# A change to a kernel

A Trainium2 kernel in raw Bass. Each change is traced through the code before it is run; then its result is given, and at the end why.

## The inputs

From the reference program:

~~~python
D_MODEL = 1024
BATCH = 1
SEQ = 256
DEPTH = 2
DEC_BATCH = 8
DEC_SEQ = 8
PAST_LEN = 2048
PAGE_SIZE = 128
BRANCH_W = D_MODEL // 2
H_A = 4
DH_A = BRANCH_W // H_A
H_B = 4
DH_B = BRANCH_W // H_B
H_C = 4
DH_C = BRANCH_W // H_C
W_D = BRANCH_W
CONV_W = 3
N_BRANCH = 4
D_FF = 4 * D_MODEL
CHUNK = 64
ROPE_BASE = 10000.0
LN_EPS = 1e-5
NEG_BIG = -1e30
GATE_CLAMP = 1.0 - 1e-6
ALPHA = (2 * DEPTH) ** 0.25
BETA = (8 * DEPTH) ** -0.25
SPLIT_SIZES = (BRANCH_W,) * 4 + (H_A, H_A) + (BRANCH_W,) * 4 + (BRANCH_W,) * 4 + (BRANCH_W,) * 3
P_IN = 15 * BRANCH_W + 2 * H_A
kernel_name = 'hybrid_mlstm_ret_hgrn2_conv_step'
_drawn_inputs = setup_inputs
def setup_inputs(seed: int = 0) -> dict:
    key = jax.random.key(seed)
    ks = jax.random.split(key, 32)
    f32 = jnp.float32
    nrm = lambda k, s: jax.random.normal(k, s, f32)
    return {
        'x_prompt': nrm(ks[0], (BATCH, SEQ, D_MODEL)),
        'x_sample': nrm(ks[1], (DEC_BATCH, DEC_SEQ, D_MODEL)),
        'state_mlstm_C': 0.5 * nrm(ks[2], (DEPTH, DEC_BATCH, H_A, DH_A, DH_A)),
        'state_mlstm_n': 0.5 * nrm(ks[3], (DEPTH, DEC_BATCH, H_A, DH_A)),
        'state_mlstm_m': 2.0 + nrm(ks[4], (DEPTH, DEC_BATCH, H_A)),
        'state_ret': nrm(ks[5], (DEPTH, DEC_BATCH, H_B, DH_B, DH_B)),
        'state_hgrn': 0.5 * nrm(ks[6], (DEPTH, DEC_BATCH, H_C, DH_C, DH_C)),
        'state_conv': nrm(ks[7], (DEPTH, DEC_BATCH, CONV_W - 1, W_D)),
        'w_in': nrm(ks[8], (DEPTH, D_MODEL, P_IN)) * D_MODEL ** -0.5,
        'b_mlstm_gate': jnp.concatenate([0.1 * nrm(ks[9], (DEPTH, H_A)),
                                         jnp.linspace(3.0, 6.0, H_A, dtype=f32)[None, :] + 0.1 * nrm(ks[10], (DEPTH, H_A))], axis=-1),
        'norm_a': 1.0 + 0.05 * nrm(ks[11], (DEPTH, BRANCH_W)),
        'norm_b': 1.0 + 0.05 * nrm(ks[12], (DEPTH, BRANCH_W)),
        'norm_c': 1.0 + 0.05 * nrm(ks[13], (DEPTH, BRANCH_W)),
        'lb_c': 0.5 * nrm(ks[14], (DEPTH, H_C * DH_C)),
        'conv_w': nrm(ks[15], (DEPTH, CONV_W, W_D)) * CONV_W ** -0.5,
        'w_branch': nrm(ks[16], (DEPTH, N_BRANCH, BRANCH_W, D_MODEL)) * (BRANCH_W ** -0.5 * BETA),
        'w_gate': nrm(ks[17], (DEPTH, D_MODEL, N_BRANCH * D_MODEL)) * D_MODEL ** -0.5,
        'b_gate': 0.1 * nrm(ks[18], (DEPTH, N_BRANCH * D_MODEL)),
        'w_out': nrm(ks[19], (DEPTH, D_MODEL, D_MODEL)) * (D_MODEL ** -0.5 * BETA),
        'ln1_g': 1.0 + 0.05 * nrm(ks[20], (DEPTH, D_MODEL)),
        'ln1_b': 0.02 * nrm(ks[21], (DEPTH, D_MODEL)),
        'ln2_g': 1.0 + 0.05 * nrm(ks[22], (DEPTH, D_MODEL)),
        'ln2_b': 0.02 * nrm(ks[23], (DEPTH, D_MODEL)),
        'w_up': nrm(ks[24], (DEPTH, D_MODEL, D_FF)) * D_MODEL ** -0.5,
        'w_down': nrm(ks[25], (DEPTH, D_FF, D_MODEL)) * (D_FF ** -0.5 * BETA),
    }
def setup_inputs(seed=0):
    import zlib
    import numpy as np
    out = dict(_drawn_inputs(seed))
    spreads = {}
    factors = {'norm_a': 8.0, 'norm_b': 8.0, 'norm_c': 8.0, 'b_gate': 7.052}
    for name, (base, spread) in spreads.items():
        noise = np.random.default_rng([zlib.crc32(name.encode()), seed]).standard_normal(out[name].shape)
        drawn = base * np.exp(spread * noise) if base else spread * noise
        out[name] = __import__('jax').numpy.asarray(drawn.astype(out[name].dtype))
    for name, factor in factors.items():
        out[name] = (out[name] * factor).astype(out[name].dtype)
    return out
~~~

## The kernel

This version passes the check below. Parts that the changes do not touch are left out, as marked.

~~~python
from contextlib import ExitStack
import concourse.bass as bass
from concourse import mybir
ALU = mybir.AluOpType
ACT = mybir.ActivationFunctionType
F32 = mybir.dt.float32
F32R = mybir.dt.float32r
BF16 = mybir.dt.bfloat16
U32 = mybir.dt.uint32
P = 128
DEPTH, SEQ, NB, DS = 2, 256, 8, 8
NS = NB * DS
NQ = 32 // DS
T = SEQ + NS
H = 4
DM = 1024
KD = DM // P
KF = 4 * KD
ALPHA = (2 * DEPTH) ** 0.25
# ... lines 20 to 25 left out
RING = 3
PARTS = 4
BANKS = 3
LEVELS = (4, 8, 16, 32, 64)
PN, PCW, PBG, PLN, PLB = 0, 12, 24, 56, 88
NPAR = 92
# ... lines 32 to 43 left out
    for kind in ("vC", "fC", "qC", "gC", "cD", "xD", "bD", "vA", "qA", "kA", "oA", "ifA"):
# ... lines 45 to 52 left out
    for kind in ("vB", "qB", "kB", "gB"):
# ... lines 54 to 61 left out
SLOTS = slots_of_layer()
NSLOT = len(SLOTS)
# ... lines 64 to 70 left out
    for i, (kind, a, b) in enumerate(SLOTS):
# ... lines 72 to 88 left out
    kind, a, _ = tile
# ... lines 90 to 94 left out
LTILES = tiles_of_layer()
NTILE = len(LTILES)
def freed(engine, n):
    full, rest = divmod(n, NTILE)
    per = sum(frees(t) == engine for t in LTILES)
    return full * per + sum(frees(t) == engine for t in LTILES[:rest])
# ... lines 101 to 132 left out
def schedule_of_layer():
    index = {s: i for i, s in enumerate(SLOTS)}
    last = lambda kind: index[("in", kind, H - 1)]
# ... lines 136 to 146 left out
    before = {index[("gate", "C", 0)]: "C", index[("br", "A", 0)]: "A", index[("br", "B", 0)]: "B"}
# ... lines 148 to 169 left out
    for item in SCHEDULE:
# ... lines 171 to 200 left out
    for item, rows in zip(SCHEDULE, PHASE_TABLE):
# ... lines 202 to 217 left out
    kind, _, b = SLOTS[i]
# ... lines 219 to 221 left out
TILE_SLOT = slot_of_tile()
def ends_norm(i):
    return {("out", KD - 1, 0): 0, ("down", KD - 1, 3): 1}.get(SLOTS[i])
def norm_input(i):
    kind, a, b = SLOTS[i]
    if kind == "out":
        return a, 0
# ... lines 229 to 235 stand in the diff
    with ExitStack() as ctx:
        def sb(name, shape, dt=F32, where=ctx):
# ... lines 238 to 245 stand in the diff
        with ExitStack() as early:
            zc = sb("zc", [P, 4, H, T], F32, early)
            vc = sb("vc", [P, H, 3, P], F32, early)
# ... lines 249 to 258 left out
        mix = sb("mix", [P, KD, T])
# ... lines 260 to 262 left out
        ee = sb("ee", [P, SP4])
# ... lines 264 to 267 left out
        kt = sb("kt", [P, 3, P])
        vw = sb("vw", [P, 2, P])
        pst = sb("pst", [P, 2, P])
        hh = sb("hh", [P, T])
        sq = sb("sq", [P, T])
        rs = sb("rs", [P, T])
        tt = sb("tt", [P, BANKS, T])
# ... lines 275 to 279 left out
        ones = sb("ones", [P, 2, P])
        negb = sb("negb", [P, SP4], BF16)
        idb = sb("idb", [P, P], BF16)
        prm = sb("prm", [P, DEPTH, NPAR])
# ... lines 284 to 292 left out
        cbs = sb("cbs", [P, DEPTH, H, NB, 2])
        cou = sb("cou", [P, H, 1 + NB, 2])
        iff = sb("iff", [P, 3, 2 * H])
# ... lines 296 to 301 stand in the diff
            off, n = CONST_AT[name]
            return con[0:rows, off:off + n]
        ident = c_("ident")
        first_in, const_in, small_in = sem("first_in"), sem("const_in"), sem("small_in")
        x_in = [sem(f"x_in{i}") for i in range(KD // 2)]
        raw_in = [sem(f"raw_in{i}") for i in range(RING)]
        lo_done, slot_done = sem("lo_done"), sem("slot_done")
        hi_done = {"act": sem("hi_done_act"), "dve": sem("hi_done_dve")}
        tile_free = {"act": sem("tile_free_act"), "dve": sem("tile_free_dve")}
        act_part = sem("act_part")
        dve_part = sem("dve_part")
        mix_done = {e: sem(f"mix_done_{e}") for e in ("pe", "act", "dve")}
        setup_dve, setup_act, setup_lb, setup_pool = sem("setup_dve"), sem("setup_act"), sem("setup_lb"), sem("setup_pool")
# ... lines 315 to 322 stand in the diff
        s_in = [sem("s_in0"), sem("s_in1")]
        block = ctx.enter_context(nc.Block())
# ... lines 325 to 339 left out
        def follow(eng, layer, waits):
            for e, count in waits:
# ... lines 342 to 353 stand in the diff
                return
            n = layer * NTILE + last + 1
            for e in ("act", "dve"):
                if freed(e, n):
                    eng.wait_ge(tile_free[e], freed(e, n))
        @block.sync
        def _(sp):
            sp.dma_start(raw[:, 0, :, :], w[0, 0]).then_inc(raw_in[0], 16)
            for i in range(KD // 2):
                sp.dma_start(mix[:, 2 * i:2 * i + 2, :], x[:, 2 * i:2 * i + 2, :]).then_inc(x_in[i], 16)
# ... lines 364 to 366 left out
            sp.dma_start(prm[:, :, :], par).then_inc(first_in, 16)
            for layer in range(DEPTH):
                for i in range(NSLOT):
                    c = layer * NSLOT + i + RING
                    if c < DEPTH * NSLOT:
                        sp.wait_ge(lo_done, c - RING + 1)
                        sp.dma_start(raw[:, c % RING, :, :], w[c // NSLOT, c % NSLOT]).then_inc(raw_in[c % RING], 16)
# ... lines 374 to 376 left out
                    if layer == 0 and i == 1 + PARTS:
                        sp.dma_start(ee[:, :], cst[:, NCONST:NCONST + SP4]).then_inc(const_in, 16)
# ... lines 379 to 401 left out
            for m in range(KD):
                sp.wait_ge(y_ready, m + 1)
                sp.dma_start(y_out[:, m, :], mix[:, m, :]).then_inc(y_sent, 16)
            sp.wait_ge(y_sent, 16 * KD)
            sp.wait_ge(s_out, 32 * DEPTH * HEADS_PER_LAYER)
            sp.wait_ge(small_out, 16 * 3 * DEPTH)
        @block.gpsimd
        def _(pool):
            nc.gpsimd.memset(ones[:, 0, :], 1.0)
            nc.gpsimd.memset(ones[:, 1, :], 1.0 / P)
            nc.gpsimd.memset(pt[:, :, :], 0.0)
# ... lines 413 to 425 stand in the diff
            shift(2 * DEPTH - 1)
        @block.scalar
        def _(act):
            nc.scalar.preload_act_table_set("natural_log_exp_and_others")
            chain = [0]
            def link(ins):
                chain[0] += 1
                ins.then_inc(act_chain, 1)
                act.wait_ge(act_chain, chain[0])
            def split_hi(c):
                if c >= DEPTH * NSLOT or hi_engine(c) != "act":
                    return
                act.wait_ge(raw_in[c % RING], 16 * (c // RING + 1))
                if c >= RING:
                    act.wait_ge(slot_done, c - RING + 1)
                nc.scalar.activation(whi[:, c % RING, :, :], raw[:, c % RING, :, :],
                                     ACT.Copy).then_inc(hi_done["act"], 1)
            def evict(layer, i):
# ... lines 444 to 446 left out
                ps = bank[:, 0:T]
                t = tt[:, g % BANKS, :]
                if kind in ("br", "out", "down") or a == "xD":
                    return
                act.wait_ge(slot_done, layer * NSLOT + TILE_SLOT[i] + 1)
                free = tile_free["act"]
                if kind == "vt":
                    v = va if a == "vA" else vc
# ... lines 455 to 461 stand in the diff
                    if kind == "gate":
                        j = KD * BRANCH[a] + b
                        link(nc.scalar.activation(t, ps, ACT.Abs, bias=prm[:, layer, PBG + j:PBG + j + 1]))
                    else:
                        link(nc.scalar.activation(t, ps, ACT.Abs))
                    link(nc.scalar.activation(t, t, ACT.Exp, scale=-1.0))
                    nc.scalar.activation(t, t, ACT.Ln, bias=1.0).then_inc(act_part, 1)
                elif a[0] == "v":
                    nc.scalar.activation(vf[:, b % 2, :], ps, ACT.Copy).then_inc(free, 1)
                elif a == "ifA":
                    nc.scalar.activation(iff_fm[:, :], bank[0:2 * H, 0:T], ACT.Identity,
                                         bias=bif[:, layer:layer + 1]).then_inc(free, 1)
                elif a in ("qA", "kA", "qB", "kB"):
                    dst = (q_of if a[0] == "q" else k_of)(a[1], b)
                    nc.scalar.activation(dst, ps, ACT.Copy, scale=KSCALE if a[0] == "k" else 1.0).then_inc(free, 1)
                else:
                    nc.scalar.activation(bd[:, b, :], ps, ACT.Copy).then_inc(free, 1)
            def evict_second(layer, i):
# ... lines 480 to 484 left out
                if kind == "gate":
                    act.wait_ge(tile_free["dve"], freed("dve", g + 1))
# ... lines 487 to 490 left out
                if a == "oA":
                    nc.scalar.activation(za[:, 2, b, :], t, ACT.Exp).then_inc(tile_free["act"], 1)
                else:
                    nc.scalar.activation(t, t, ACT.Exp, scale=-1.0 if a == "fC" else 1.0).then_inc(act_part, 1)
            def phase(stage, n, h, k, layer, done):
# ... lines 496 to 522 left out
                elif stage == "num":
# ... lines 524 to 529 left out
                    else:
                        nc.scalar.activation(sq[:, :], xp[3][:, 0:T], ACT.Square)
                        done(nc.scalar.activation(hh[:, :], xp[3][:, 0:T], ACT.Copy))
                elif stage in ("a_sq", "b_mean"):
                    done(nc.scalar.activation(sq[:, :], hh[:, :], ACT.Square))
# ... lines 535 to 566 stand in the diff
            for layer in range(DEPTH):
                tile = 0
                for item, rows in zip(SCHEDULE, PHASE_TABLE):
                    if item[0] == "slot":
                        slot_i = item[1]
# ... lines 572 to 582 left out
                        if layer == 0 and slot_i == H - 1:
                            act.wait_ge(setup_lb, 1)
                            nc.scalar.activation(oml[:, 1, :], oml[:, 0, :], ACT.Exp).then_inc(setup_act, 1)
                            act.wait_ge(setup_dve, 1)
# ... lines 587 to 596 stand in the diff
                            continue
                        follow(act, layer, before)
                        if k == 0:
                            settled(act, layer, *item[1:])
                        phase(*item[1:], k, layer, lambda ins: ins.then_inc(mix_done["act"], 1))
        @block.vector
        def _(dve):
            V = nc.vector
            chain = [0]
            def link(ins):
                chain[0] += 1
                ins.then_inc(dve_chain, 1)
# ... lines 609 to 615 stand in the diff
            V.tensor_tensor(oml[:, 0, :], prm[:, 1, PLB:PLB + H], prm[:, 0, PLB:PLB + H], ALU.subtract).then_inc(setup_lb, 1)
            dve.wait_ge(setup_act, 1)
            link(V.tensor_scalar_add(oml[:, 1, :], oml[:, 1, :], 1.0))
            link(V.reciprocal(oml[:, 1, :], oml[:, 1, :]))
            V.memset(oml[:, 0, :], 1.0).then_inc(setup_dve, 1)
            dve.wait_ge(setup_dve, 1)
            def split_hi(c):
                if c >= DEPTH * NSLOT or hi_engine(c) != "dve":
                    return
                dve.wait_ge(raw_in[c % RING], 16 * (c // RING + 1))
                dve.wait_ge(slot_done, c - RING + 1) if c >= RING else None
                V.tensor_copy(whi[:, c % RING, :, :], raw[:, c % RING, :, :]).then_inc(hi_done["dve"], 1)
            def evict_second(layer, i):
# ... lines 629 to 634 left out
                dve.wait_ge(act_part, act_parts[0])
                if a == "fC":
                    V.tensor_scalar(zc[:, 1, b, :], t, oml[:, layer, b:b + 1], None, ALU.mult).then_inc(tile_free["dve"], 1)
                else:
                    V.tensor_tensor(zc[:, 0 if a == "qC" else 3, b, :], gps[g % BANKS][:, 0:T], t,
                                    ALU.mult).then_inc(tile_free["dve"], 1)
            def evict(layer, i):
                g = layer * NTILE + i
                kind, a, b = LTILES[i]
                if frees(LTILES[i]) != "dve" and not sigmoids(LTILES[i]):
                    return
                ps = gps[g % BANKS][:, 0:T]
# ... lines 647 to 669 stand in the diff
                    V.tensor_tensor(t, ps, t, ALU.subtract).then_inc(free, 1)
                elif kind == "br":
                    if a == "C":
                        V.tensor_tensor(mix[:, b, :], ps, gt[:, b % 4, :], ALU.mult).then_inc(free, 1)
                        return
                    link(V.tensor_tensor(ps, ps, gt[:, b % 4, :], ALU.mult))
                    if a != "B":
                        V.tensor_tensor(mix[:, b, :], ps, mix[:, b, :], ALU.add).then_inc(free, 1)
# ... lines 678 to 680 left out
                    V.tensor_tensor(al[:, b, :], ps, ah[:, b, :].bitcast(F32), ALU.subtract).then_inc(free, 1)
                elif a == "xD":
# ... lines 683 to 685 left out
                    V.tensor_tensor(sample_u(b)[:, :, 2:2 + DS], per_seq(ps[:, SEQ:T]), per_seq(bd[:, b, SEQ:T]),
                                    ALU.mult).then_inc(free, 1)
                elif a == "fC":
                    V.scalar_tensor_tensor(out=t, in0=ps, scalar=0.0, in1=t, op0=ALU.max, op1=ALU.add).then_inc(dve_part, 1)
                else:
                    V.scalar_tensor_tensor(out=t, in0=ps, scalar=0.0, in1=t, op0=ALU.min,
                                           op1=ALU.subtract).then_inc(dve_part, 1)
# ... lines 693 to 731 left out
            def phase(stage, n, h, k, layer, done):
# ... lines 733 to 814 left out
                elif stage in ("num", "a_sq"):
                    if n == "A":
                        ends, mask = (ee[:, 255:256], ee[:, 383:384]), own[:, :]
# ... lines 818 to 820 left out
                    elif n == "B":
                        toend = c_("toend")[:, 2 * h:2 * h + 2]
                        ends, mask = (toend[:, 0:1], toend[:, 1:2]), fade[:, h, :]
                    else:
                        ends, mask = None, same[:, :]
# ... lines 826 to 852 left out
                elif stage == "conv":
# ... lines 854 to 856 left out
                    up, us = ud[:, h, 0:SEQ + 2], sample_u(h)
# ... lines 858 to 868 left out
                elif stage == "d_split":
                    z = slice(2 * h, 2 * h + 2)
                    link(V.tensor_copy(yh[:, Y_PAIR["D"], z, :], bd[:, z, :]))
                    done(V.tensor_tensor(yl[:, Y_PAIR["D"], z, :], bd[:, z, :], yh[:, Y_PAIR["D"], z, :].bitcast(F32),
                                         ALU.subtract))
            def split_y(n, h, y):
# ... lines 875 to 936 stand in the diff
                tile = 0
                for item, rows in zip(SCHEDULE, PHASE_TABLE):
                    if item[0] == "slot":
                        slot_i = item[1]
                        earlier = range(tile - tiles_in(slot_i - 1) if slot_i else 0, tile)
# ... lines 942 to 945 left out
                        for _ in range(tiles_in(item[1])):
                            if frees(LTILES[tile]) == "dve" and LTILES[tile][0] != "gate":
                                n_free = freed("dve", layer * NTILE + tile)
                                if n_free:
                                    dve.wait_ge(tile_free["dve"], n_free)
                            if LTILES[tile][0] == "br":
                                gate = LTILES.index(("gate", *LTILES[tile][1:]))
                                dve.wait_ge(gate_ready, gates_before(layer * NTILE + gate + 1))
# ... lines 954 to 958 left out
                        if layer == 0 and slot_i == 2 * H - 1:
                            dve.wait_ge(const_in, 16 * (PARTS + 1))
                            dve.wait_ge(small_in, 64)
                            each = c_("vmask", NS).rearrange("p (h b) -> p h b", h=H)
                            V.tensor_tensor(same[:, :], c_("seqmask", NS)[:, 0:NQ], c_("seqmask", NS)[:, NQ:NB], ALU.add)
# ... lines 964 to 978 stand in the diff
                            continue
                        follow(dve, layer, before)
                        if k == 0:
                            settled(dve, layer, *item[1:])
                        phase(*item[1:], k, layer, lambda ins: ins.then_inc(mix_done["dve"], 1))
        @block.tensor
        def _(pe):
            M = nc.tensor.matmul
# ... lines 987 to 990 left out
            def tile_bank(layer, i):
                g = layer * NTILE + i
                if g >= BANKS:
                    e = frees(LTILES[(g - BANKS) % NTILE])
                    pe.wait_ge(tile_free[e], freed(e, g - BANKS + 1))
                return gps[g % BANKS]
            def pair(layer, i, tile):
                c = layer * NSLOT + i
# ... lines 999 to 1008 stand in the diff
                                summed = LTILES.index(("br", "B", k))
                                pe.wait_ge(tile_free["dve"], freed("dve", layer * NTILE + summed + 1))
# ... lines 1011 to 1017 stand in the diff
                if turns_values(i):
                    last = turn_values(layer, i, tile)
                last.then_inc(slot_done, 1)
            def turn_values(layer, i, tile):
                bank = tile_bank(layer, tile + 1)
                if layer == 0 and i == 1:
                    pe.wait_ge(first_in, 32)
                pe.wait_ge(tile_free["act"], freed("act", layer * NTILE + tile))
                return turn(bank, vf[:, SLOTS[i - 1][2] % 2, :])
            def slot(layer, i, tile):
# ... lines 1028 to 1031 left out
                if kind == "br":
# ... lines 1033 to 1039 left out
                                         yl[:, pair, k, :], k == 0, k == H - 1)
                    last.then_inc(slot_done, 1)
                    return
# ... lines 1043 to 1050 stand in the diff
                            up = LTILES.index(("up", f, 0))
                            pe.wait_ge(tile_free["dve"], freed("dve", layer * NTILE + up + 1))
                        xhi, xlo = ah[:, f, :], al[:, f, :]
                        first, end = f == 0, f == KF - 1
                    elif kind == "out":
                        xhi, xlo = ah[:, k, :], al[:, k, :]
                        first, end = k == 0, k == KD - 1
# ... lines 1058 to 1083 stand in the diff
                return last
            def scores(bank, n, h):
                q, k = q_of(n, h), k_of(n, h)
                M(bank[:, 0:256], k[:, 0:P], q[:, 0:SEQ], start=True, stop=False, skip_group_check=True)
                M(bank[:, 256:384], k[:, P:SEQ], q[:, P:SEQ], start=False, stop=False, skip_group_check=True)
# ... lines 1089 to 1188 left out
            for layer in range(DEPTH):
                tile = 0
                for item, rows in zip(SCHEDULE, PHASE_TABLE):
                    if item[0] == "slot":
                        slot_i = i = item[1]
                        kind, a, b = SLOTS[i]
                        if paired(i) and (layer or i > 1):
                            pair(layer, i, tile)
# ... lines 1197 to 1206 stand in the diff
                            continue
                        if stages == 0:
                            pe.wait_ge(setup_pool, 1)
# ... lines 1210 to 1214 left out
                        phase(*item[1:], k, layer, rows, lambda ins: ins.then_inc(mix_done["pe"], 1))
# ... lines 1216 to 1273 left out
    for layer in range(DEPTH):
        for i, (kind, p, q) in enumerate(SLOTS):
# ... lines 1276 to 1328 left out
~~~

## The check

Each version is built for the chip and then run in the instruction-level simulator with its race detector on. The run must end, and the outputs must be finite and agree with the reference within bounds. A version can fail by a data race, a semaphore race, a deadlock, NaN or inf, wrong values, a read of memory that it has not written, or a refusal by the build. The simulator fills memory that was never written with NaN and refuses most reads of bytes that still belong to an earlier tile.

## Change 1, to the kernel above

~~~diff
--- before.py
+++ after.py
@@ -229,7 +229,12 @@
     return (a, 1) if kind == "down" and b == 3 else (None, None)
 def paired(i):
     return i == 1 or SLOTS[i] in (("out", 1, 0), ("up", 1, 0))
+def added_before(q):
+    return (2 * KD - 1) * (q // 2) + KD * (q % 2)
+def totals_before(q):
+    return (2 * KD - 5) * (q // 2) + (KD - 2) * (q % 2)
 HALF = KD // 2
+TG = T + 2
 SHIFT_DVE = 3
 HEADS_PER_LAYER = 3 * H
 def trunk(nc, w, x, cst, par, ifb, st, n0, m0, cb, y_out, sp_out, ss_out, n_out, m_out, c_out):
@@ -238,8 +243,8 @@
             return where.enter_context(nc.sbuf_tensor(name, shape, dt))
         def sem(name):
             return ctx.enter_context(nc.semaphore(name))
-        xh = sb("xh", [P, KD, T], F32R)
-        xl = sb("xl", [P, KD, T], F32R)
+        xh = sb("xh", [P, KD, TG], F32R)
+        xl = sb("xl", [P, KD, TG], F32R)
         raw = sb("raw", [P, RING, KD, P])
         whi = sb("whi", [P, RING, KD, P], F32R)
         wlo = sb("wlo", [P, RING, KD, P], F32R)
@@ -296,6 +301,7 @@
         gb = sb("gb", [P, 3, 2 * H])
         af = sb("af", [P, 3, H])
         eps = sb("eps", [P, 1])
+        zg = sb("zg", [P, BANKS, 2])
         gps = [ctx.enter_context(nc.psum_tensor(f"gps{i}", [P, 512], F32)) for i in range(BANKS)]
         xp = [ctx.enter_context(nc.psum_tensor(f"xp{i}", [P, 512], F32)) for i in range(5)]
         def c_(name, rows=P):
@@ -315,8 +321,10 @@
         x_hi, x_lo = sem("x_hi"), sem("x_lo")
         dve_chain, act_chain = sem("dve_chain"), sem("act_chain")
         gate_ready = sem("gate_ready")
-        ln_half, ln_center, ln_sq, ln_sqsum = sem("ln_half"), sem("ln_center"), sem("ln_sq"), sem("ln_sqsum")
-        ln_sum, ln_added = sem("ln_sum"), sem("ln_added")
+        ln_half, ln_sqsum = sem("ln_half"), sem("ln_sqsum")
+        ln_pair, ln_total, ln_added = sem("ln_pair"), sem("ln_total"), sem("ln_added")
+        ln_block, ln_seen = sem("ln_block"), sem("ln_seen")
+        up_fixed = sem("up_fixed")
         ln_mean, ln_shift, ln_shifted = sem("ln_mean"), sem("ln_shift"), sem("ln_shifted")
         ln_var, ln_rstd, ln_scaled, y_ready = sem("ln_var"), sem("ln_rstd"), sem("ln_scaled"), sem("y_ready")
         s_out, small_out, y_sent = sem("s_out"), sem("small_out"), sem("y_sent")
@@ -342,12 +350,16 @@
                 count = layer * PHASES_PER_LAYER[e] + max(count, 0)
                 if count:
                     eng.wait_ge(mix_done[e], count)
-        def centered(eng, layer, which, m):
-            if m <= HALF:
-                eng.wait_ge(ln_center, (HALF + 2) * (2 * layer + which) + m + 1)
-            else:
-                t = LTILES.index(("down", m, 3) if which else ("out", m, 0))
-                eng.wait_ge(tile_free["dve"], freed("dve", layer * NTILE + t + 1))
+        def around(m):
+            return xp[3 + m % 2][:, 0:T]
+        def scaled_square(m):
+            return xp[1 + m % 2][:, 0:T]
+        total = kt[:, :, :].rearrange("p a c -> p (a c)")[:, 0:T]
+        squares_sum = ee[:, 0:T]
+        def gain_of(layer, which, m):
+            return prm[:, layer, PLN + 16 * which + m:PLN + 16 * which + m + 1]
+        def bias_of(layer, which, m):
+            return prm[:, layer, PLN + 16 * which + 8 + m:PLN + 16 * which + 9 + m]
         def settled(eng, layer, stage, n, h):
             last = last_tile_of(stage, n, h)
             if last is None:
@@ -413,13 +425,13 @@
             nc.gpsimd.memset(qw[:, :, NS:], 0.0)
             nc.gpsimd.memset(iff[:, :, :], 0.0).then_inc(setup_pool, 1)
             def shift(q):
-                pool.wait_ge(ln_shift, 2 * q + 1)
+                pool.wait_ge(ln_shift, 2 * q + 2)
+                pool.wait_ge(ln_seen, KD * (q + 1))
                 for m in range(SHIFT_DVE, KD):
-                    pool.wait_ge(ln_sq, KD * q + m + 1)
-                    nc.gpsimd.tensor_tensor(mix[:, m, :], mix[:, m, :], sq[:, :], ALU.subtract).then_inc(ln_shifted, 1)
+                    nc.gpsimd.tensor_tensor(mix[:, m, :], mix[:, m, :], sq[:, :], ALU.add).then_inc(ln_shifted, 1)
             for c in range(DEPTH * NSLOT):
-                if c >= RING and ends_norm((c - RING) % NSLOT) is not None:
-                    shift(2 * ((c - RING) // NSLOT) + ends_norm((c - RING) % NSLOT))
+                if c >= RING and ends_norm((c - RING) % NSLOT) == 1:
+                    shift(2 * ((c - RING) // NSLOT) + 1)
                 pool.wait_ge(hi_done[hi_engine(c)], rounded(hi_engine(c), c + 1))
                 nc.gpsimd.tensor_tensor(wlo[:, c % RING, :, :], raw[:, c % RING, :, :],
                                         whi[:, c % RING, :, :].bitcast(F32), ALU.subtract).then_inc(lo_done, 1)
@@ -455,7 +467,8 @@
                     nc.scalar.activation(v[:, b, 0:2, :], bank[:, 0:2 * P].rearrange("p (a c) -> p a c", a=2), ACT.Copy)
                     nc.scalar.activation(v[0:NS, b, 2, :], bank[0:NS, 2 * P:3 * P], ACT.Copy).then_inc(free, 1)
                 elif kind == "up":
-                    nc.scalar.activation(t, ps, ACT.Relu).then_inc(act_part, 1)
+                    act.wait_ge(up_fixed, KF * layer + a + 1)
+                    nc.scalar.activation(t, ps, ACT.Relu, bias=zg[:, g % BANKS, 1:2]).then_inc(act_part, 1)
                 elif sigmoids(LTILES[i]):
                     if g >= BANKS and gates_before(g - BANKS + 1):
                         act.wait_ge(gate_ready, gates_before(g - BANKS + 1))
@@ -535,32 +548,43 @@
                 elif stage == "fin":
                     link(nc.scalar.activation(rs[:, :], xp[4][:, 0:T], ACT.Ln, scale=1.0 / P, bias=eps[:, 0:1]))
                     done(nc.scalar.activation(rs[:, :], rs[:, :], ACT.Exp, scale=-0.5))
-            def squares(layer, which, m):
-                for j in {HALF: range(3), HALF + 1: range(3, HALF + 2)}.get(m, range(m, m + 1) if m > HALF else ()):
-                    e = KD * (2 * layer + which) + j
-                    centered(act, layer, which, j)
-                    if j >= BANKS:
-                        act.wait_ge(ln_added, (KD - 2) * (2 * layer + which) + max(j - BANKS, 1))
-                    nc.scalar.activation(tt[:, j % BANKS, :], mix[:, j, :], ACT.Square).then_inc(ln_sq, 1)
-            def layer_norm(layer, which):
+            def see_block(layer, which, m):
+                q = 2 * layer + which
+                if m < 2:
+                    act.wait_ge(ln_block, 2 * q + m + 1)
+                else:
+                    i = LTILES.index(("down", m, 3) if which else ("out", m, 0))
+                    act.wait_ge(tile_free["dve"], freed("dve", layer * NTILE + i + 1))
+                if which == 0:
+                    nc.scalar.activation(xh[:, m, 0:T], around(m), ACT.Copy, scale=gain_of(layer, 0, m))
+                if which and m == KD - 1:
+                    nc.scalar.activation(tt[:, 0, :], mix[:, m, :], ACT.Square).then_inc(ln_seen, 1)
+                    return
+                if m > 1:
+                    act.wait_ge(ln_added, added_before(q) + m - 1)
+                nc.scalar.activation(scaled_square(m), around(m), ACT.Square)
+                nc.scalar.activation(mix[:, m, :], around(m), ACT.Copy).then_inc(ln_seen, 1)
+            def statistics(layer, which):
                 q = 2 * layer + which
                 act.wait_ge(ln_mean, q + 1)
-                nc.scalar.activation(sq[:, :], xp[1][:, 0:T], ACT.Copy, scale=1.0 / KD).then_inc(ln_shift, 1)
-                nc.scalar.activation(hh[:, :], xp[1][:, 0:T], ACT.Square, scale=1.0 / KD).then_inc(ln_shift, 1)
+                nc.scalar.activation(hh[:, :], xp[0][:, 0:T], ACT.Square, scale=1.0 / KD).then_inc(ln_shift, 1)
+                nc.scalar.activation(sq[:, :], xp[0][:, 0:T], ACT.Copy, scale=-1.0 / KD).then_inc(ln_shift, 1)
                 act.wait_ge(ln_var, q + 1)
                 link(nc.scalar.activation(rs[:, :], rs[:, :], ACT.Ln, bias=eps[:, 0:1]))
                 nc.scalar.activation(rs[:, :], rs[:, :], ACT.Exp, scale=-0.5).then_inc(ln_rstd, 1)
+            def normalize(layer):
                 for m in range(KD):
-                    act.wait_ge(ln_scaled, KD * q + m + 1)
-                    bias = prm[:, layer, PLN + 16 * which + 8 + m:PLN + 16 * which + 9 + m]
-                    if q == 2 * DEPTH - 1:
-                        nc.scalar.activation(mix[:, m, :], mix[:, m, :], ACT.Identity, bias=bias).then_inc(y_ready, 1)
+                    act.wait_ge(ln_scaled, KD * layer + m + 1)
+                    if layer == DEPTH - 1:
+                        nc.scalar.activation(mix[:, m, :], mix[:, m, :], ACT.Identity,
+                                             bias=bias_of(layer, 1, m)).then_inc(y_ready, 1)
                     else:
-                        nc.scalar.activation(xh[:, m, :], mix[:, m, :], ACT.Identity, bias=bias).then_inc(x_hi, 1)
+                        nc.scalar.activation(xh[:, m, 0:T], mix[:, m, :], ACT.Identity,
+                                             bias=bias_of(layer, 1, m)).then_inc(x_hi, 1)
             split_hi(0)
             for k in range(KD):
                 act.wait_ge(x_in[k // 2], 16)
-                nc.scalar.activation(xh[:, k, :], mix[:, k, :], ACT.Copy).then_inc(x_hi, 1)
+                nc.scalar.activation(xh[:, k, 0:T], mix[:, k, :], ACT.Copy).then_inc(x_hi, 1)
             split_hi(1)
             split_hi(2)
             seconds = [0]
@@ -587,10 +611,13 @@
                         if layer == 0 and slot_i == 3 * H - 1:
                             act.wait_ge(setup_dve, 2)
                         m, which = norm_input(slot_i)
-                        if m is not None:
-                            squares(layer, which, m)
+                        if m is not None and m > 1:
+                            for j in range(3) if m == 2 else (m,):
+                                see_block(layer, which, j)
                         if ends_norm(item[1]) is not None:
-                            layer_norm(layer, ends_norm(item[1]))
+                            statistics(layer, ends_norm(item[1]))
+                        if ends_norm(item[1]) == 1:
+                            normalize(layer)
                         continue
                     for k, (engine, before, _) in enumerate(rows):
                         if engine != "act":
@@ -609,7 +636,7 @@
                 dve.wait_ge(dve_chain, chain[0])
             for k in range(KD):
                 dve.wait_ge(x_hi, k + 1)
-                V.tensor_tensor(xl[:, k, :], mix[:, k, :], xh[:, k, :].bitcast(F32), ALU.subtract).then_inc(x_lo, 1)
+                V.tensor_tensor(xl[:, k, 0:T], mix[:, k, :], xh[:, k, 0:T].bitcast(F32), ALU.subtract).then_inc(x_lo, 1)
             dve.wait_ge(first_in, 32)
             V.tensor_copy(idb[:, :], ident)
             V.memset(eps[:, :], EPS)
@@ -647,23 +674,26 @@
                 t = tt[:, g % BANKS, :]
                 free = tile_free["dve"]
                 if kind in ("out", "down"):
-                    link(V.tensor_tensor(mix[:, a, :], xh[:, a, :].bitcast(F32), xl[:, a, :].bitcast(F32), ALU.add))
-                    if a > HALF:
-                        link(V.scalar_tensor_tensor(out=mix[:, a, :], in0=mix[:, a, :], scalar=ALPHA, in1=hh[:, :],
-                                                    op0=ALU.mult, op1=ALU.subtract))
-                    else:
-                        link(V.tensor_scalar(mix[:, a, :], mix[:, a, :], ALPHA, None, ALU.mult))
-                if kind in ("br", "out", "down") or a == "xD":
+                    evict_block(layer, int(kind == "down"), a, i, ps)
+                    return
+                if kind == "up":
+                    dve.wait_ge(slot_done, layer * NSLOT + TILE_SLOT[i] + 1)
+                    link(V.tensor_copy(zg[:, g % BANKS, :], gps[g % BANKS][:, T:TG]))
+                    link(V.scalar_tensor_tensor(out=ps, in0=sq[:, :], scalar=zg[:, g % BANKS, 0:1], in1=ps,
+                                                op0=ALU.mult, op1=ALU.add))
+                    if a == 0:
+                        dve.wait_ge(ln_rstd, 2 * layer + 1)
+                    V.tensor_tensor(ps, ps, rs[:, :], ALU.mult).then_inc(up_fixed, 1)
+                if kind == "br" or a == "xD":
                     dve.wait_ge(slot_done, layer * NSLOT + TILE_SLOT[i] + 1)
                 else:
                     act_parts[0] += 1
                     dve.wait_ge(act_part, act_parts[0])
                 if kind == "up":
-                    link(V.tensor_tensor(ps, ps, t, ALU.mult))
+                    link(V.scalar_tensor_tensor(out=ps, in0=ps, scalar=zg[:, g % BANKS, 1:2], in1=t,
+                                                op0=ALU.add, op1=ALU.mult))
                     link(V.tensor_copy(ah[:, a, :], ps))
                     V.tensor_tensor(al[:, a, :], ps, ah[:, a, :].bitcast(F32), ALU.subtract).then_inc(free, 1)
-                elif kind in ("out", "down"):
-                    V.tensor_tensor(mix[:, a, :], mix[:, a, :], ps, ALU.add).then_inc(free, 1)
                 elif kind == "gate":
                     j = KD * BRANCH[a] + b
                     link(V.tensor_scalar(ps, ps, prm[:, layer, PBG + j:PBG + j + 1], 0.0, ALU.add, ALU.min))
@@ -875,62 +905,101 @@
                 pair = Y_PAIR[n]
                 link(V.tensor_copy(yh[:, pair, h, :], y))
                 return V.tensor_tensor(yl[:, pair, h, :], y, yh[:, pair, h, :].bitcast(F32), ALU.subtract)
-            def add_block(layer, which, m):
-                total = hh if m < HALF else sq
-                first = m in (1, HALF + 1)
-                ins = V.tensor_tensor(total[:, :], mix[:, m - 1, :] if first else total[:, :], mix[:, m, :], ALU.add)
-                if m in (HALF - 1, KD - 2):
-                    ins.then_inc(ln_sum, 1)
+            def evict_block(layer, which, m, i, ps):
+                q = 2 * layer + which
+                free = tile_free["dve"]
+                mine = mix[:, m, :]
+                if which:
+                    link(V.tensor_tensor(mine, mine, sq[:, :], ALU.add))
+                    link(V.scalar_tensor_tensor(out=mine, in0=mine, scalar=gain_of(layer, 0, m), in1=rs[:, :],
+                                                op0=ALU.mult, op1=ALU.mult))
+                    link(V.tensor_scalar(mine, mine, bias_of(layer, 0, m), ALPHA, ALU.add, ALU.mult))
+                elif m == 0:
+                    ends = prm[:, layer, PLN:PLN + 2 * KD].rearrange("p (a m) -> p m a", a=2)
+                    link(V.tensor_copy(xh[:, :, T:TG], ends))
+                    V.tensor_tensor(xl[:, :, T:TG], ends, xh[:, :, T:TG].bitcast(F32), ALU.subtract)
+                if m == 2:
+                    center_pair(layer, which)
+                if which and m > 1:
+                    link(V.tensor_tensor(mine, mine, hh[:, :], ALU.subtract))
+                dve.wait_ge(slot_done, layer * NSLOT + TILE_SLOT[i] + 1)
+                if not which:
+                    link(V.scalar_tensor_tensor(out=ps, in0=xh[:, m, 0:T].bitcast(F32), scalar=ALPHA, in1=ps,
+                                                op0=ALU.mult, op1=ALU.add))
+                    out = mine if m == 0 else ps
+                    ins = V.scalar_tensor_tensor(out=out, in0=xl[:, m, 0:T].bitcast(F32), scalar=ALPHA, in1=ps,
+                                                 op0=ALU.mult, op1=ALU.add)
+                    if m == 0:
+                        ins.then_inc(free, 1)
+                    else:
+                        link(ins)
+                elif m == 0 or m == KD - 1:
+                    V.tensor_tensor(mine, mine, ps, ALU.add).then_inc(free, 1)
+                elif m == 1:
+                    link(V.tensor_tensor(ps, mine, ps, ALU.add))
+                if m == 1:
+                    V.tensor_tensor(hh[:, :], mix[:, 0, :], ps, ALU.add).then_inc(ln_pair, 1)
+                    V.tensor_copy(mine, ps).then_inc(free, 1)
+                if m == 2:
+                    finish_block(layer, which, 0)
+                if m > 1 and not (which and m == KD - 1):
+                    dve.wait_ge(ln_added, added_before(q) + m - 1)
+                    if which:
+                        V.tensor_tensor(around(m), mine, ps, ALU.add).then_inc(free, 1)
+                    else:
+                        V.tensor_tensor(around(m), ps, hh[:, :], ALU.subtract).then_inc(free, 1)
+                if m == 2 or m > 2 and not which:
+                    finish_block(layer, which, m - 1)
+                if m > 1 and which and m < KD - 1 or not which and m == KD - 1:
+                    dve.wait_ge(free, freed("dve", layer * NTILE + i + 1))
+                    finish_block(layer, which, m)
+            def center_pair(layer, which):
+                q = 2 * layer + which
+                dve.wait_ge(ln_half, q + 1)
+                link(V.tensor_scalar(hh[:, :], xp[0][:, 0:T], 0.5, None, ALU.mult))
+                for j in range(2):
+                    V.scalar_tensor_tensor(out=around(j), in0=xp[0][:, 0:T], scalar=-0.5, in1=mix[:, j, :],
+                                           op0=ALU.mult, op1=ALU.add).then_inc(ln_block, 1)
+            def finish_block(layer, which, j):
+                q = 2 * layer + which
+                dve.wait_ge(ln_seen, KD * q + j + 1)
+                if which == 0:
+                    V.scalar_tensor_tensor(out=xl[:, j, 0:T], in0=around(j), scalar=gain_of(layer, 0, j),
+                                           in1=xh[:, j, 0:T].bitcast(F32), op0=ALU.mult, op1=ALU.subtract).then_inc(x_lo, 1)
+                if j == 2:
+                    V.tensor_copy(total, around(j)).then_inc(ln_total, 1)
+                elif j > 2:
+                    dve.wait_ge(ln_total, totals_before(q) + j - 2)
+                    V.tensor_tensor(total, total, around(j), ALU.add).then_inc(ln_total, 1)
+                if j == 0:
+                    V.tensor_copy(squares_sum, scaled_square(j)).then_inc(ln_added, 1)
                 else:
-                    link(ins)
-            def add_squares(layer, which, blocks_):
-                q = 2 * layer + which
-                for j in blocks_:
-                    dve.wait_ge(ln_sq, KD * q + j + 1)
-                    if j > 1:
-                        dve.wait_ge(ln_added, (KD - 2) * q + j - 1)
-                    V.tensor_tensor(rs[:, :], tt[:, 0, :] if j == 1 else rs[:, :], tt[:, j % BANKS, :],
-                                    ALU.add).then_inc(ln_added, 1)
-            def center(layer, which, m):
-                q = 2 * layer + which
-                if m == HALF:
-                    dve.wait_ge(ln_half, q + 1)
-                    for j in range(HALF + 1):
-                        V.scalar_tensor_tensor(out=mix[:, j, :], in0=xp[0][:, 0:T], scalar=-1.0 / HALF, in1=mix[:, j, :],
-                                               op0=ALU.mult, op1=ALU.add).then_inc(ln_center, 1)
-                    V.tensor_scalar(hh[:, :], xp[0][:, 0:T], 1.0 / HALF, None, ALU.mult).then_inc(ln_center, 1)
-                    dve.wait_ge(ln_center, (HALF + 2) * (q + 1))
-                elif m < KD - 1:
-                    add_block(layer, which, m)
-                    add_squares(layer, which, (1, 2) if m == HALF + 1 else (3, 4, 5))
-                else:
-                    add_squares(layer, which, (6,))
-            def layer_norm(layer, which):
+                    dve.wait_ge(ln_added, added_before(q) + j)
+                    V.tensor_tensor(squares_sum, squares_sum, scaled_square(j), ALU.add).then_inc(ln_added, 1)
+            def statistics(layer, which):
                 q = 2 * layer + which
                 dve.wait_ge(ln_shift, 2 * (q + 1))
                 dve.wait_ge(ln_sqsum, q + 1)
-                V.scalar_tensor_tensor(out=rs[:, :], in0=xp[2][:, 0:T], scalar=1.0 / DM, in1=hh[:, :],
+                V.scalar_tensor_tensor(out=rs[:, :], in0=xp[1][:, 0:T], scalar=1.0 / DM, in1=hh[:, :],
                                        op0=ALU.mult, op1=ALU.subtract).then_inc(ln_var, 1)
+            def normalize(layer):
                 for m in range(SHIFT_DVE):
-                    last = V.tensor_tensor(mix[:, m, :], mix[:, m, :], sq[:, :], ALU.subtract)
+                    last = V.tensor_tensor(mix[:, m, :], mix[:, m, :], sq[:, :], ALU.add)
                 link(last)
-                dve.wait_ge(ln_rstd, q + 1)
-                last = q == 2 * DEPTH - 1
+                dve.wait_ge(ln_rstd, 2 * layer + 2)
                 for m in range(KD):
                     if m >= SHIFT_DVE:
-                        dve.wait_ge(ln_shifted, (KD - SHIFT_DVE) * q + m - SHIFT_DVE + 1)
-                    gain = prm[:, layer, PLN + 16 * which + m:PLN + 16 * which + m + 1]
-                    V.scalar_tensor_tensor(out=mix[:, m, :], in0=mix[:, m, :], scalar=gain, in1=rs[:, :],
+                        dve.wait_ge(ln_shifted, (KD - SHIFT_DVE) * layer + m - SHIFT_DVE + 1)
+                    V.scalar_tensor_tensor(out=mix[:, m, :], in0=mix[:, m, :], scalar=gain_of(layer, 1, m), in1=rs[:, :],
                                            op0=ALU.mult, op1=ALU.mult).then_inc(ln_scaled, 1)
-                    if m and not last:
-                        low_part(layer, which, q, m - 1)
-                if not last:
-                    low_part(layer, which, q, KD - 1)
-            def low_part(layer, which, q, m):
-                bias = prm[:, layer, PLN + 16 * which + 8 + m:PLN + 16 * which + 9 + m]
-                dve.wait_ge(x_hi, KD * (q + 1) + m + 1)
-                V.scalar_tensor_tensor(out=xl[:, m, :], in0=mix[:, m, :], scalar=bias, in1=xh[:, m, :].bitcast(F32),
-                                       op0=ALU.add, op1=ALU.subtract).then_inc(x_lo, 1)
+                    if m and layer < DEPTH - 1:
+                        low_part(layer, m - 1)
+                if layer < DEPTH - 1:
+                    low_part(layer, KD - 1)
+            def low_part(layer, m):
+                dve.wait_ge(x_hi, KD * (layer + 1) + m + 1)
+                V.scalar_tensor_tensor(out=xl[:, m, 0:T], in0=mix[:, m, :], scalar=bias_of(layer, 1, m),
+                                       in1=xh[:, m, 0:T].bitcast(F32), op0=ALU.add, op1=ALU.subtract).then_inc(x_lo, 1)
             act_parts = [0]
             dve.wait_ge(setup_pool, 1)
             for layer in range(DEPTH):
@@ -964,15 +1033,10 @@
                             V.tensor_tensor(fade[:, :, :], each[:, :, 0:NQ], each[:, :, NQ:NB], ALU.add)
                             V.tensor_copy(negb[:, :], ee[:, :]).then_inc(setup_dve, 1)
                             dve.wait_ge(setup_dve, 2)
-                        m, which = norm_input(slot_i)
-                        if m is not None and m:
-                            dve.wait_ge(tile_free["dve"], freed("dve", layer * NTILE + tile))
-                            if m < HALF:
-                                add_block(layer, which, m)
-                            else:
-                                center(layer, which, m)
                         if ends_norm(item[1]) is not None:
-                            layer_norm(layer, ends_norm(item[1]))
+                            statistics(layer, ends_norm(item[1]))
+                        if ends_norm(item[1]) == 1:
+                            normalize(layer)
                         continue
                     for k, (engine, before, _) in enumerate(rows):
                         if engine != "dve":
@@ -999,10 +1063,13 @@
                 pe.wait_ge(lo_done, c + 1)
                 out = [None, None]
                 step = HALF if SLOTS[i][0] == "out" else 1
+                width = TG if SLOTS[i][0] == "up" else T
                 for k0 in range(0, KD, step):
+                    if SLOTS[i][0] == "up" and k0 == KD - 2:
+                        block_sums(layer)
                     for j in range(2):
                         if k0 == 0:
-                            out[j] = tile_bank(layer, tile - 1 + j)[:, 0:T]
+                            out[j] = tile_bank(layer, tile - 1 + j)[:, 0:width]
                         hi, lo = whi[:, (c - 1 + j) % RING], wlo[:, (c - 1 + j) % RING]
                         for k in range(k0, k0 + step):
                             if SLOTS[i][0] == "out":
@@ -1011,7 +1078,7 @@
                                 xhi, xlo = ah[:, k, :], al[:, k, :]
                             else:
                                 pe.wait_ge(x_lo, KD * (2 * layer + (i > 1)) + k + 1)
-                                xhi, xlo = xh[:, k, :], xl[:, k, :]
+                                xhi, xlo = xh[:, k, 0:width], xl[:, k, 0:width]
                             last = dense(out[j], hi[:, k, :], lo[:, k, :], xhi, xlo, k == 0, k == KD - 1)
                         if k == KD - 1 and j == 0:
                             last.then_inc(slot_done, 1)
@@ -1043,8 +1110,11 @@
                 if kind == "down":
                     out = tile_bank(layer, tile)[:, 0:T] if b == 0 else gps[(layer * NTILE + tile) % BANKS][:, 0:T]
                 else:
-                    out = tile_bank(layer, tile)[:, 0:T]
+                    width = TG if kind == "up" else T
+                    out = tile_bank(layer, tile)[:, 0:width]
                 for k in range(KD):
+                    if (kind, a, k) == ("out", 2, 5) or (kind, a, b, k) == ("down", 2, 0, 5):
+                        pair_mean(layer, int(kind == "down"))
                     if kind == "down":
                         f = KD * b + k
                         if a == 0:
@@ -1058,26 +1128,31 @@
                     else:
                         if layer == 0 and i == 0:
                             pe.wait_ge(x_lo, k + 1)
-                        xhi, xlo = xh[:, k, :], xl[:, k, :]
+                        xhi, xlo = xh[:, k, 0:width], xl[:, k, 0:width]
                         first, end = k == 0, k == KD - 1
                     last = dense(out, hi[:, k, :], lo[:, k, :], xhi, xlo, first, end)
                 if turns_values(i):
                     last = turn_values(layer, i, tile)
                 last.then_inc(slot_done, 1)
-            def half_mean(layer, which):
-                q = 2 * layer + which
-                pe.wait_ge(ln_sum, 2 * q + 1)
+            def pair_mean(layer, which):
+                pe.wait_ge(ln_pair, 2 * layer + which + 1)
                 M(xp[0][:, 0:T], ones[:, 1, :], hh[:, :], start=True, stop=True).then_inc(ln_half, 1)
-            def layer_norm(layer, which):
-                q = 2 * layer + which
-                pe.wait_ge(ln_sum, 2 * q + 2)
-                M(xp[1][:, 0:T], ones[:, 1, :], sq[:, :], start=True, stop=False)
-                centered(pe, layer, which, KD - 1)
-                M(xp[1][:, 0:T], ones[:, 1, :], mix[:, KD - 1, :], start=False, stop=True).then_inc(ln_mean, 1)
-                pe.wait_ge(ln_added, (KD - 2) * (q + 1))
-                M(xp[2][:, 0:T], ones[:, 0, :], rs[:, :], start=True, stop=False)
-                pe.wait_ge(ln_sq, KD * (q + 1))
-                M(xp[2][:, 0:T], ones[:, 0, :], tt[:, (KD - 1) % BANKS, :], start=False, stop=True).then_inc(ln_sqsum, 1)
+            def block_sums(layer):
+                q = 2 * layer
+                pe.wait_ge(ln_total, totals_before(q + 1))
+                M(xp[0][:, 0:T], ones[:, 1, :], total, start=True, stop=True).then_inc(ln_mean, 1)
+                pe.wait_ge(ln_added, added_before(q + 1))
+                M(xp[1][:, 0:T], ones[:, 0, :], squares_sum, start=True, stop=True).then_inc(ln_sqsum, 1)
+            def last_sums(layer):
+                q = 2 * layer + 1
+                pe.wait_ge(ln_total, totals_before(q + 1))
+                M(xp[0][:, 0:T], ones[:, 1, :], total, start=True, stop=False)
+                pe.wait_ge(ln_added, added_before(q + 1))
+                M(xp[1][:, 0:T], ones[:, 0, :], squares_sum, start=True, stop=False)
+                pe.wait_ge(tile_free["dve"], freed("dve", layer * NTILE + LTILES.index(("down", KD - 1, 3)) + 1))
+                M(xp[0][:, 0:T], ones[:, 1, :], mix[:, KD - 1, :], start=False, stop=True).then_inc(ln_mean, 1)
+                pe.wait_ge(ln_seen, KD * (q + 1))
+                M(xp[1][:, 0:T], ones[:, 0, :], tt[:, 0, :], start=False, stop=True).then_inc(ln_sqsum, 1)
             def turn(out_bank, src):
                 for i, (lo, n) in enumerate(TILES):
                     last = nc.tensor.transpose(out_bank[0:n, i * P:(i + 1) * P], src[:, lo:lo + n], ident)
@@ -1197,10 +1272,8 @@
                         elif not (i + 1 < NSLOT and paired(i + 1)) or layer == 0 and i == 0:
                             slot(layer, i, tile)
                         tile += tiles_in(i)
-                        if kind in ("out", "down") and (a, b) == (HALF, 0):
-                            half_mean(layer, int(kind == "down"))
-                        if ends_norm(i) is not None:
-                            layer_norm(layer, ends_norm(i))
+                        if ends_norm(i) == 1:
+                            last_sums(layer)
                         continue
                     for k, (engine, before, _) in enumerate(rows):
                         if engine != "pe":
~~~

### Trace

1. Hunks in order.
 - Helpers: `added_before`, `totals_before`, `TG = 322`.
 - `xh` and `xl` become `[P, KD, TG]`. New `zg` `[P, 3, 2]`. Per partition growth is 64 + 64 + 24 bytes.
 - Semaphores: `ln_pair`, `ln_total`, `ln_block`, `ln_seen`, `up_fixed` in; `ln_center`, `ln_sq`, `ln_sum` out.
 - `around` is xp3/xp4, `scaled_square` is xp1/xp2, `total` lies in `kt`, `squares_sum` in `ee`.
 - gpsimd: shift only after the down norm, adding `sq` (now minus the mean).
 - scalar: Relu with a `zg` bias; `see_block`, `statistics`, `normalize`.
 - vector: up correction, `evict_block`, `center_pair`, `finish_block`.
 - tensor: up width TG; `pair_mean`, `block_sums`, `last_sums`.

2. Counts. For which=0, `finish_block` runs j=0..7: 8 `ln_added`, 6 `ln_total` (j=2..7). For which=1, j=0..6: 7 and 5. Per layer that is 15 and 11, which are `2 * KD - 1` and `2 * KD - 5`; the half-layer terms 8 and 6 match too. `ln_seen` rises once per `see_block`, 8 per norm, the early return included. `ln_block` gives 2 per norm, `up_fixed` 32 per layer (KF).

3. `tile_free["dve"]`: does each out/down tile add exactly one? out 0: `ins.then_inc(free, 1)`; out 1: `ins` is linked and the copy into `mine` adds; out 2..7: the write of `around(m)`. down 0 and 7: `tensor_tensor(mine, mine, ps, ...)`; down 1: the copy; down 2..6: `around`. One each.

4. Algebra. `xp0 = mean(hh)` with hh = block0 + block1; half is taken from both, so the pair sums to zero and `total` may start at j=2. out m≥2 loses `hh`, and so does down m≥2 through `mine`, block 7 included. `sq = -xp0/KD`, `hh = (xp0/KD)^2`, var = xp1/DM − hh. For up, the extra columns give W·g and W·b: `(sq*zg0 + ps)*rs`, then `+ zg1`. `ends` rearranged as `p m a` puts the gain at T and the bias at T+1. down rebuilds the normed value by `+ sq`, gain·rs, bias, ALPHA. The result matches layer norm.

5. Handshake at out 2. Question: can vector and scalar wait on each other? The vector queue, in `center_pair`, needs `ln_half`; PE issues it at k=5 of out 2 after `ln_pair`, raised at out 1. Then `ln_block` rises twice, and `finish_block(0)` waits for `ln_seen` 1. Scalar runs `see_block(0)`, needing only `ln_block` 1. `see_block(2)` waits for `ln_added` 1 (from `finish_block(0)`) and out 2's free; vector writes `around(2)` after its own `ln_added` 1 without needing `see_block(2)`. It runs through.

6. Middle trip, out 5. Vector waits `ln_added` 4 (blocks 0..3 finished), writes xp4, then finishes block 4 from xp3 and xp1. Scalar `see_block(5)` waits the free of out 5 and `ln_added` 4, so block 3's xp2 has been read before its square goes there. While scalar reads xp4 and writes xp2, vector reads xp3 and xp1: different banks. At out 7, vector writes xp4, finishes 6, then 7 after `ln_seen` 8. `see_block(7)` needs `ln_added` 6, present by then. For down, block m is finished in its own trip from m=2 through m=6 (blocks 0 and 1 in down 2's trip); block 7 stays in `mix` and its square goes to `tt[:, 0]`, whose last up reader is earlier on the vector queue.

7. Could `block_sums` inside the up pair deadlock? PE at `k0 == 6` has needed `x_lo` only through k=5 and waits `ln_total`, `ln_added` in full, both from vector's out 7 trip. Scalar and vector then sit in `statistics(layer, 0)` on `ln_mean`, `ln_shift`, `ln_sqsum`. PE must have passed `lo_done` for up 1 first. `split_hi(0..2)` are done up front with RING 3, so up 0 and up 1 should be split at out 5 and out 6; the calling lines are left out. Gpsimd no longer stops for the first norm (the old stop came only before up 2), and `lo_done` can get there. Banks for up 0 and up 1 come from out 5 and out 6, already freed. No printed cycle.

8. Bank sharing at the sums. `block_sums` writes xp0 after center reads of xp0, and xp1 after all 8 additions, so scalar's squares and vector's reads there are over. `last_sums` keeps its two accumulations in separate banks, each opened with `start=True`, as the Trainium skill's PSUM page demands per bank and quadrant.

9. Operands. The PSUM page says a VectorE instruction with two PSUM tensor inputs reads the second as zeros. `around = ps - hh`, `total + around`, `squares_sum + scaled_square`, `center_pair` with xp0 and `mix`, `sq*zg + ps`, `(ps + zg)*t`: each has one PSUM input. Scalar's per-partition gain as `scale` is a legal ACTIVATE operand on the ScalarE page. 322 fp32 columns are 1288 bytes, inside one bank.

10. First writes. `xh[:, :, T:TG]` is written by linked `tensor_copy` at out 0, `xl` follows on the same queue; PE reads them only after a later `x_lo`. Gate and value matmuls use width T. `zg[g % 3]` is copied after `slot_done`, and its scalar reader is behind `up_fixed`; its rewrite three tiles on follows the `act_part` wait. `squares_sum` and `total` begin with copies at j=0 and j=2.

11. Overwrites. Scalar rewrites `xh[m]` after vector's residual read, signalled by free or `ln_block`; `xl[m]` is rewritten by vector after `ln_seen`. `hh` is rewritten by scalar after `ln_mean`, which follows every vector subtraction. `sq` and `rs` survive from `statistics(layer, 0)` to down 7; scalar's next write to `sq` follows `ln_mean` of q+1, which follows down 7's free. The mean column of block 7 is read by PE before `ln_mean`; gpsimd shifts after `ln_shift` 2q+2 and `ln_seen` 8(q+1).

12. Does `kt` or `ee` carry constants lost here? `ee` is loaded as the source of `negb`, which is copied before; the printed gpsimd memsets touch neither. Their phase lines are left out, so how each is refilled in layer 1 is not visible.

13. `up_fixed`: scalar at up a waits a+1; vector raises it before waiting on `act_part`. Up 0 first waits `ln_rstd` 2·layer+1, raised by scalar's earlier `statistics`. `x_hi` waits in `low_part` drop to 8(layer+1)+m+1, matching 8 initial plus 8 from `normalize(0)`.

14. Weighing: no fault found. Riskiest is the reuse of xp3/xp4 between vector and scalar, closed by `dve.wait_ge(ln_added, added_before(q) + m - 1)` behind `finish_block`'s `ln_seen` wait. Residual doubt lies in the unseen phase lines for `kt`, `ee`, xp3, xp4 and in the space total. The forecast is a pass.

Verdict before the run: it passes the check (chance of passing: 85 in 100).

### Result

The version passed the check. It also gave the right result on a Trainium2 chip.

## Why change 1 passed

A near version failed with a data race:

~~~text
RaceCondition: Single-core race (core 0)
WRITE(xp3) without proper synchronization with prior op READ(xp3) which is DVE instruction #672, but this WRITE is only synchronized with DVE instructions through #671.
Prior Instruction I-5732 : DVE TensorScalarPtr wait:S[ln_seen]>=1 out=[dt.float32r@xl_set:[[2576, 128], [1, 320]]] in=[dt.float32@xp3_set:[[512, 128], [1, 320]], dt.float32@prm_set+56:[[184, 128], [1, 1]], dt.float32@xh_set:[[2576, 128], [1, 320]]] op0=AluOpType.mult reverse0=False op1=AluOpType.subtract reverse1=False apply_transpose=False is_tensor_scalar_addr=False is_scalar_tensor_tensor=True is_tensor_tensor_scan=False negate_second_output=False  update:S[x_lo]++1
[cut]
~~~

From that version to this one:

~~~diff
--- before.py
+++ after.py
@@ -944,4 +944,5 @@
                     finish_block(layer, which, 0)
                 if m > 1 and not (which and m == KD - 1):
+                    dve.wait_ge(ln_added, added_before(q) + m - 1)
                     if which:
                         V.tensor_tensor(around(m), mine, ps, ALU.add).then_inc(free, 1)
~~~

The easiest place to break is out 2 on the vector queue. `finish_block(layer, which, 0)` reads `around(0)`, which is xp3, to form `xl[:, 0, 0:T]`. A few lines later `V.tensor_tensor(around(m), ps, hh[:, :], ALU.subtract)` with m = 2 writes xp3 again, since `3 + m % 2` is 3 for both blocks. Queue order alone does not satisfy the checker.

The line that keeps it right is `dve.wait_ge(ln_added, added_before(q) + m - 1)`. At m = 2 it waits for one increment past the norm's base. That increment comes from `V.tensor_copy(squares_sum, scaled_square(j)).then_inc(ln_added, 1)`, issued in the same `finish_block` call after the xl instruction, so its completion covers the read of xp3.

The near version lacks only this line. Its message names a read of xp3 by DVE #672 and a write to xp3 synchronized only through #671. The prior instruction waits `S[ln_seen]>=1`, writes xl, reads xp3 and updates `S[x_lo]`: this is `finish_block(0)` of the first norm. The writing instruction is cut from the message, but the added wait stands directly before the writes of `around(m)`, and the first of these to write xp3 after that read is the out 2 write.

The rule, that a vector write must be synchronized with an earlier vector read of the same bytes, comes from the message. The Trainium skill's VectorE page measures only a stale read after a write; no chip run of the near version is shown.

The trace in hindsight. The forecast was right. Step 14 decided it: it names xp3/xp4 as the riskiest reuse and quotes the very `ln_added` wait that the near version lacks. Step 5 had already placed that wait before the write of `around(2)`, though it examined deadlock there, not vector's own earlier read; step 6 gave scalar's handshake with the right banks. The recounts of 8 and 7 `ln_added`, 6 and 5 `ln_total`, and 64 + 64 + 24 bytes agree with the code. Steps 7 and 12, and the residual doubt in step 14, rested on left-out lines: the `split_hi` calls, the phase uses of `kt`, `ee`, xp3 and xp4, and the space total. The pass settles these doubts for this version.

To carry over. When a change alternates two PSUM banks between blocks, check that each vector write into a bank has a wait or an explicit drain covering vector's own last read of it, such as a wait for an increment raised by a later vector instruction, and not only the other engines' reads.
